# A change to a kernel

A Trainium2 kernel in raw Bass. Each change is traced through the code before it is run; then its result is given, and at the end why.

## The inputs

From the reference program:

~~~python
D_MODEL = 1024
BATCH = 1
SEQ = 256
DEPTH = 2
CHUNK = 64
N_META = 16
Q_BLOCK = 128
EPS = 1e-6
ROPE_THETA = 10000.0
RET_HEADS = 4
RET_QK_DIM = 128
RET_V_DIM = 128
RET_QK_W = RET_HEADS * RET_QK_DIM
RET_WIDTH = RET_HEADS * RET_V_DIM
MLA_HEADS = 4
MLA_NOPE = 128
MLA_ROPE = 64
MLA_V = 128
MLA_Q_RANK = 256
MLA_KV_RANK = 128
MLA_WIDTH = MLA_HEADS * MLA_V
MIX_WIDTH = RET_WIDTH + MLA_WIDTH
IN_SIZES = (RET_QK_W, RET_QK_W, RET_WIDTH, RET_WIDTH, MLA_Q_RANK, MLA_KV_RANK, MLA_ROPE)
D_IN = sum(IN_SIZES)
IN_SPLITS = tuple(int(s) for s in np.cumsum(IN_SIZES)[:-1])
D_FF = 3584
N_EXPERTS = 8
TOP_K = 2
N_DENSE = (DEPTH + 1) // 2
N_MOE = DEPTH // 2
kernel_name = "hybrid_retention_mla_moe_chunk_causal"
_drawn_inputs = setup_inputs
def setup_inputs(seed: int = 0) -> dict:
    key = jax.random.key(seed)
    ks = jax.random.split(key, 24)
    f32 = jnp.float32
    def nrm(k, shape, fan_in):
        return jax.random.normal(k, shape, f32) * (fan_in ** -0.5)
    def gain(k, shape):
        return 1.0 + 0.02 * jax.random.normal(k, shape, f32)
    return {
        "x": jax.random.normal(ks[0], (BATCH, SEQ, D_MODEL), f32),
        "meta_tokens": jax.random.normal(ks[1], (N_META, D_MODEL), f32),
        "attn_norm": gain(ks[2], (DEPTH, D_MODEL)),
        "w_in": nrm(ks[3], (DEPTH, D_MODEL, D_IN), D_MODEL),
        "q_norm": gain(ks[4], (DEPTH, MLA_Q_RANK)),
        "w_uq": nrm(ks[5], (DEPTH, MLA_Q_RANK, MLA_HEADS * (MLA_NOPE + MLA_ROPE)), MLA_Q_RANK),
        "kv_norm": gain(ks[6], (DEPTH, MLA_KV_RANK)),
        "w_ukv": nrm(ks[7], (DEPTH, MLA_KV_RANK, MLA_HEADS * (MLA_NOPE + MLA_V)), MLA_KV_RANK),
        "ret_out_gain": gain(ks[8], (DEPTH, RET_WIDTH)),
        "mla_out_gain": gain(ks[9], (DEPTH, MLA_WIDTH)),
        "w_out": nrm(ks[10], (DEPTH, MIX_WIDTH, D_MODEL), MIX_WIDTH),
        "ffn_norm": gain(ks[11], (DEPTH, D_MODEL)),
        "dense_w_gate": nrm(ks[12], (N_DENSE, D_MODEL, D_FF), D_MODEL),
        "dense_w_up": nrm(ks[13], (N_DENSE, D_MODEL, D_FF), D_MODEL),
        "dense_w_down": nrm(ks[14], (N_DENSE, D_FF, D_MODEL), D_FF),
        "router_w": nrm(ks[15], (N_MOE, D_MODEL, N_EXPERTS), D_MODEL),
        "moe_w_gate": nrm(ks[16], (N_MOE, N_EXPERTS, D_MODEL, D_FF), D_MODEL),
        "moe_w_up": nrm(ks[17], (N_MOE, N_EXPERTS, D_MODEL, D_FF), D_MODEL),
        "moe_w_down": nrm(ks[18], (N_MOE, N_EXPERTS, D_FF, D_MODEL), D_FF),
        "final_norm": gain(ks[19], (D_MODEL,)),
    }
def setup_inputs(seed=0):
    import zlib
    import numpy as np
    out = dict(_drawn_inputs(seed))
    spreads = {}
    factors = {'ret_out_gain': 4.641, 'final_norm': 8.163, 'q_norm': 3.572, 'ffn_norm': 3.396}
    for name, (base, spread) in spreads.items():
        noise = np.random.default_rng([zlib.crc32(name.encode()), seed]).standard_normal(out[name].shape)
        drawn = base * np.exp(spread * noise) if base else spread * noise
        out[name] = __import__('jax').numpy.asarray(drawn.astype(out[name].dtype))
    for name, factor in factors.items():
        out[name] = (out[name] * factor).astype(out[name].dtype)
    return out
~~~

## The kernel

This version passes the check below. Parts that the changes do not touch are left out, as marked.

~~~python
from contextlib import ExitStack
import numpy as np
import concourse.bass as bass
from concourse import mybir
F32 = mybir.dt.float32
F32R = mybir.dt.float32r
I32 = mybir.dt.int32
ALU = mybir.AluOpType
ACT = mybir.ActivationFunctionType
AX = mybir.AxisListType
P = 128
D = 1024
DK = D // P
META = 16
FRAMES = 256
L = META + FRAMES
CHUNK = 64
EPS = 1e-6
HEADS = 4
QR, KVR = 256, 128
ROPE = 64
SCALE = (P + ROPE) ** -0.5
DFF = 3584
EXPERTS = 8
CAP = 128
BIG = 1e30
SCRATCH = 13632
GAIN_AT = 10144
# ... lines 29 to 37 left out
CHUNKS = DFF // 256
FFN_UNITS = 3 * CHUNKS
# ... lines 40 to 44 left out
ROUNDS = FRAMES // CAP
PASSES = ROUNDS * EXPERTS
SLOT_COLS = PASSES + 1
# ... lines 48 to 50 left out
C_ID = 4 * L
C_TRI, C_IOTA = C_ID + P, C_ID + 2 * P
# ... lines 53 to 81 left out
SPLIT_OF = {}
# ... lines 83 to 86 left out
MOE_SPLIT = len(SPLIT_OF)
UNIT_OF = {v: k for k, v in SPLIT_OF.items()} | {MOE_SPLIT + n: MOE_AT + n for n in range(AHEAD)}
def build(nc, stream, h0, gains, router_w, fnorm, consts, out):
    with ExitStack() as ctx:
        def sb(name, shape, dt=F32):
            return ctx.enter_context(nc.sbuf_tensor(name, shape, dt))
        def sem(name):
            return ctx.enter_context(nc.semaphore(name))
# ... lines 95 to 99 left out
        sq3 = sq[:, :].rearrange("p (k t) -> p k t", k=8)
        scratch = sb("scratch", [P, SCRATCH])
        parts = sb("parts", [P, 24 * L], F32R)
        half_a, half_b, half_c = [
            [parts[:, a:a + 4 * L].rearrange("p (k t) -> p k t", k=4) for a in (at, at + 4 * L)] for at in (0, 8 * L, 16 * L)]
        ad = parts[:, 16 * L:24 * L].rearrange("p (b f t) -> p b f t", b=4, f=2)
        ad_hi, ad_lo = [ad[:, 0], ad[:, 1]], [ad[:, 2], ad[:, 3]]
        rows_in_halves = [(half_b, half_c), (half_b, half_a), (half_b, half_a)]
# ... lines 108 to 113 stand in the diff
        c_sb = sb("c_sb", [P, C_COLS])
        rw_sb = sb("rw_sb", [P, DK, EXPERTS])
        rw_gain = sb("rw_gain", [P, DK, EXPERTS])
        ones = sb("ones", [P, P])[:, :]
        warm = sb("warm", [P, 1])
        eps_sb = sb("eps_sb", [P, 1])
        nmx = sb("nmx", [P, HEADS, 3])
        sums = sb("sums", [P, HEADS, 3])
# ... lines 122 to 125 left out
        slot_gate = sb("slot_gate", [P, SLOT_COLS + 1, 1])
        tok_pair = sb("tok_pair", [P, 4, 2], I32)
        tok_slot = sb("tok_slot", [P, 4], I32)
        hn_rows = nc.dram_tensor("hn_rows", (FRAMES, D), F32).ap()
        acc_rows = nc.dram_tensor("acc_rows", (FRAMES + CAP, D), F32).ap()
        slot_rows = nc.dram_tensor("slot_rows", (P * SLOT_COLS, 2), I32).ap()
        at = [0]
        def carve(n):
            a = scratch[:, at[0]:at[0] + n]
            at[0] += n
            assert at[0] <= SCRATCH, at[0]
            return a
        def carve3(a, b):
            return carve(a * b).rearrange("p (a b) -> p a b", a=a)
        qT, kT, rg = carve3(HEADS, L), carve3(HEADS, L), carve3(HEADS, L)
        qn, kn = carve3(HEADS, L), carve3(HEADS, L)
        rv, vm = carve3(3, 512), carve3(3, 512)
        qpe, kpe, ckv, cq = carve3(2, L), carve(L), carve(L), carve3(2, L)
        raw = carve3(3, L)
        turned = rg[:, 0:3, :]
        rot = carve(L)
        std = carve3(HEADS, L)
        STx, STy = carve3(2, DECAY), carve3(2, L)
        at[0] = 0
        a_dense, sil_dense = carve3(2, L), carve3(2, L)
        at[0] = 0
        acc = carve3(2, D)
# ... lines 153 to 160 stand in the diff
        logit, sel, gate = carve3(2, EXPERTS), carve3(2, EXPERTS), carve3(2, EXPERTS)
        cmp_a, cmp_b = carve3(2 * EXPERTS, EXPERTS), carve3(2 * EXPERTS, EXPERTS)
        rank = carve3(2, EXPERTS)
# ... lines 164 to 170 stand in the diff
        gain_row = scratch[:, GAIN_AT:GAIN_AT + D]
        x_rows = scratch[:, GAIN_AT + D:GAIN_AT + 2 * D]
        place = scratch[:, GAIN_AT + 2 * D:GAIN_AT + 2 * D + 2 * EXPERTS].rearrange("p (t e) -> p t e", t=2)
        placed = scratch[:, GAIN_AT + 2 * D + 16:GAIN_AT + 2 * D + 32].rearrange("p (t e) -> p t e", t=2)
        slot_f = scratch[:, GAIN_AT + 2 * D + 32:GAIN_AT + 2 * D + 36].rearrange("p (t i) -> p t i", t=2)
        slot_up = scratch[:, GAIN_AT + 2 * D + 36:GAIN_AT + 2 * D + 40].rearrange("p (t i) -> p t i", t=2)
        fn_sb = scratch[:, GAIN_AT + 2 * D + 40:GAIN_AT + 3 * D + 40]
        bank = [ctx.enter_context(nc.psum_tensor(f"bank{i}", [P, 512], F32)) for i in range(8)]
        slot_in = [sem(f"slot_in{i}") for i in range(MOE_SLOTS)]
        direct_used, split_hi, split_lo, w_used = sem("direct_used"), sem("split_hi"), sem("split_lo"), sem("w_used")
        af_ready, mixf_ready, mix_hi = sem("af_ready"), sem("mixf_ready"), sem("mix_hi")
        first_in, first_hi, first_lo = sem("first_in"), sem("first_hi"), sem("first_lo")
        row_hi, row_ready, sq_summed, mla_read = sem("row_hi"), sem("row_ready"), sem("sq_summed"), sem("mla_read")
        eps_ready, mean_ready, mean_rooted = sem("eps_ready"), sem("mean_ready"), sem("mean_rooted")
        g_done, g_scaled, rg_scaled = sem("g_done"), sem("g_scaled"), sem("rg_scaled")
        a_hi_ready = sem("a_hi_ready")
        const_in, fn_in, out_stored = sem("const_in"), sem("fn_in"), sem("out_stored")
        x_in, gains_in, rw_in = [sem(f"x_in{q}") for q in range(4)], sem("gains_in"), sem("rw_in")
        round_shifted = sem("round_shifted")
        gain_in, rw_ready, tok_sum, tok_std, tokhn_ready = (
            sem("gain_in"), sem("rw_ready"), sem("tok_sum"), sem("tok_std"), sem("tokhn_ready"))
        pack_ready, tok_square = sem("pack_ready"), sem("tok_square")
        ones_set = sem("ones_set")
        sq_ready, ms_done, std_ready, h_added = sem("sq_ready"), sem("ms_done"), sem("std_ready"), sem("h_added")
        out_done, out_free = sem("out_done"), sem("out_free")
        rot_ready, rope_done = sem("rot_ready"), sem("rope_done")
        c_ready = sem("c_ready")
        sc_done, sc_free, p1_ready, exp_done, p2_ready = (
            sem("sc_done"), sem("sc_free"), sem("p1_ready"), sem("exp_done"), sem("p2_ready"))
        pt_done, pt_free, rs_done, decayed = sem("pt_done"), sem("pt_free"), sem("rs_done"), sem("decayed")
        silu_g, mix_ready, wo_done = sem("silu_g"), sem("mix_ready"), sem("wo_done")
        gu_done, silu_done, a_ready, d_done = sem("gu_done"), sem("silu_done"), sem("a_ready"), sem("d_done")
        link_sem = sem("vector_link")
        lg_done, sel_ready, pos_done = sem("lg_done"), sem("sel_ready"), sem("pos_done")
        gexp_in, gexp_out = sem("gexp_in"), sem("gexp_out")
        tok_done, tok_free = sem("tok_done"), sem("tok_free")
        rounds_ready = sem("rounds_ready")
        e_gu, e_silu, e_a = sem("e_gu"), sem("e_silu"), sem("e_a")
        e_af, at_done, e_ahi, e_xhi, y_zero = sem("e_af"), sem("at_done"), sem("e_ahi"), sem("e_xhi"), sem("y_zero")
        ye_ready, sc_out, acc_added = sem("ye_ready"), sem("sc_out"), sem("acc_added")
        gwt_done, gwt_ready, g_ready, gt_done, xg_ready = (
            sem("gwt_done"), sem("gwt_ready"), sem("g_ready"), sem("gt_done"), sem("xg_ready"))
        table_set, table_out, slot_ready, pair_ready, slot_out, table_in = (
            sem("table_set"), sem("table_out"), sem("slot_ready"), sem("pair_ready"), sem("slot_out"), sem("table_in"))
        gates_ready, hn_out, rows_in, rows_set = sem("gates_ready"), sem("hn_out"), sem("rows_in"), sem("rows_set")
# ... lines 216 to 221 stand in the diff
        def gain(c):
            return g_sb[:, c:c + 1]
        def slot(unit):
            return ring[:, unit % SLOTS, :]
        def moe_slot(m):
            s = m % MOE_SLOTS
            return ring[:, s, :] if s < SLOTS else hT[:, :, :].rearrange("p k t -> p (k t)")[:, 0:UNIT]
# ... lines 229 to 253 left out
        def _(sp):
            def load(n, cols=UNIT):
                if n >= SLOTS:
                    old = n - SLOTS
                    if is_direct(old):
                        sp.wait_ge(direct_used, DIRECT_OF[old] + 1)
                    else:
                        sp.wait_ge(split_lo, SPLIT_OF[old] + 1)
                sp.dma_start(ring[:, n % SLOTS, 0:cols], stream[n, :, 0:cols]).then_inc(slot_in[n % SLOTS], 16)
            sp.dma_start(g_sb[:, :], gains).then_inc(gains_in, 16)
            def load_rows(q):
                sp.dma_start(hT[:, 2 * q:2 * q + 2, :], h0[:, 2 * q:2 * q + 2, :]).then_inc(x_in[q], 16)
            def load_half(j):
                c = slice(j * UNIT // 2, (j + 1) * UNIT // 2)
                sp.dma_start(ring[:, 0, c], stream[0, :, c]).then_inc(slot_in[0] if j else first_in, 16)
# ... lines 269 to 275 left out
            sp.dma_start(c_sb[:, :], consts).then_inc(const_in, 16)
            load(2)
            sp.dma_start(rw_sb[:, :, :], router_w).then_inc(rw_in, 16)
            for n in range(3, MOE_AT):
                b = n - ATTN1_AT if n >= ATTN1_AT else n
                load(n, used_cols.get(b, UNIT) if b < ATTN_UNITS else UNIT)
                if n == ATTN1_AT + U_T2:
                    sp.wait_ge(rope_done, 2 * N_ROPES)
                    sp.dma_start(gain_row, fnorm[:, 1, :]).then_inc(gain_in, 16)
            def load_round(r):
                with sp.Fori(0, EXPERTS) as e:
                    it = r * EXPERTS + e
                    for m in range(FFN_UNITS):
                        if m == SLOTS:
                            sp.wait_ge(tok_free, 4)
                        before = SLOTS if 2 <= m < SLOTS else MOE_SLOTS
                        sp.wait_ge(split_lo, it * FFN_UNITS + (MOE_SPLIT + m - before + 1))
                        sp.dma_start(moe_slot(m), stream[e * FFN_UNITS + (MOE_AT + m), :, :]).then_inc(slot_in[m % MOE_SLOTS], 16)
            sp.wait_ge(direct_used, len(DIRECT_OF))
            load_round(0)
            sp.wait_ge(rounds_ready, 1)
            rounds = sp.value_load(rounds_sb[0:1, 0:1], min_val=1, max_val=2)
            with sp.If(rounds > 1):
                with sp.Fori(1, rounds) as r:
                    load_round(r)
            with sp.Else():
                sp.nop()
# ... lines 303 to 312 stand in the diff
            nc.gpsimd.memset(eps_sb[:], EPS).then_inc(ones_set, 1)
            nc.gpsimd.memset(nmx[:], 0.0).then_inc(ones_set, 1)
            nc.gpsimd.memset(sums[:], 1.0).then_inc(ones_set, 1)
            pool.wait_ge(gains_in, 16)
            pool.wait_ge(rw_in, 16)
            g = g_sb[:, G_FFN + DK:G_FFN + 2 * DK].unsqueeze(2).to_broadcast([P, DK, EXPERTS])
            nc.gpsimd.tensor_tensor(rw_gain[:, :, :], rw_sb[:, :, :], g, ALU.mult).then_inc(rw_ready, 1)
            nc.gpsimd.iota(slot_sb[:, :, 0:1], [[0, SLOT_COLS]], base=FRAMES, channel_multiplier=1).then_inc(table_set, 1)
# ... lines 321 to 323 left out
            nc.gpsimd.memset(slot_gate[:, 0:1, :], 0.0).then_inc(table_set, 1)
# ... lines 325 to 328 left out
            pool.dma_start(acc_rows[FRAMES:FRAMES + CAP, :], c_sb[:, 0:D]).then_inc(acc_out, 16)
# ... lines 330 to 332 left out
            pool.dma_start(fn_sb, fnorm[:, 0, :]).then_inc(fn_in, 16)
# ... lines 334 to 345 left out
            nc.gpsimd.tensor_copy(slot_gate[:, 1:SLOT_COLS + 1, :], slot_sb[:, :, 1:2].bitcast(F32)).then_inc(gates_ready, 1)
            pool.wait_ge(gates_ready, 1)
            pool.dma_start(acc_rows[0:FRAMES, :].rearrange("(t p) d -> p t d", t=2), acc[:, :, :]).then_inc(acc_out, 16)
            pool.wait_ge(rows_set, 1)
            pool.wait_ge(hn_out, 16)
            def rows_of(n):
                pool.indirect_dma_start(
                    out=x_rows, out_offset=None, in_=hn_rows,
                    in_offset=bass.IndirectOffsetOnAxis(ap=slot_sb[:, n, 0:1], axis=0),
                    bounds_check=FRAMES - 1, oob_is_err=False).then_inc(rows_in, 16)
            def add_rows(n):
                pool.indirect_dma_start(
                    out=acc_rows, out_offset=bass.IndirectOffsetOnAxis(ap=slot_sb[:, n, 0:1], axis=0),
                    in_=ye, in_offset=None, compute_op=ALU.add).then_inc(acc_out, 16)
            def passes(first):
                for n in range(first, first + EXPERTS):
                    pool.wait_ge(gt_done, 2 * n + 2)
                    rows_of(n + 1)
                    if n:
                        pool.wait_ge(ye_ready, n + 1)
                        add_rows(n - 1)
            def take_back(count):
                pool.wait_ge(acc_out, 32 + 16 * (count - 1))
                pool.dma_start(acc[:, :, :], acc_rows[0:FRAMES, :].rearrange("(t p) d -> p t d", t=2)).then_inc(acc_in, 16)
            passes(0)
            pool.wait_ge(rounds_ready, 1)
            rounds = pool.value_load(rounds_sb[0:1, 0:1], min_val=1, max_val=ROUNDS)
# ... lines 373 to 378 left out
        def _(pe):
# ... lines 380 to 386 left out
            def mm(dst, lhsT, rhs, start, stop, inc=None):
                return release(nc.tensor.matmul(dst, lhsT, rhs, start=start, stop=stop), inc)
            def turn(dst, src, inc=None):
                n = src.shape[0]
                return release(nc.tensor.transpose(dst, src, ident[0:n, 0:n]), inc)
# ... lines 392 to 395 left out
            def keep_clock(count, b=6):
                for _ in range(count):
                    mm(bank[b][:, 0:P], ones, ones, True, True)
# ... lines 399 to 627 left out
            def dense():
                def gate_up(c):
                    for j, kind in enumerate("gu"):
# ... lines 631 to 644 left out
                        used_up.append((w_used, 1))
                        if first:
                            square_sum(1)
                def down(c):
# ... lines 649 to 658 left out
                    used_up.append((w_used, 1))
# ... lines 660 to 664 left out
            def routing():
# ... lines 666 to 668 left out
                mm(b[:, 0:8], tri, sel[:, 0, :], True, True)
                mm(b[:, 8:16], ones, sel[:, 0, :], True, False)
                mm(b[:, 8:16], tri, sel[:, 1, :], False, True)
                mm(b[:, 16:24], ones, sel[:, 0, :], True, False)
                mm(b[:, 16:24], ones, sel[:, 1, :], False, True, pos_done)
            def gather_first():
                pe.wait_ge(tok_free, 4)
                pe.wait_ge(g_ready, 1)
                for d in range(DK):
                    if d % 4 == 0:
                        pe.wait_ge(tokhn_ready, 2 * (d // 4) + 2)
                    for t in range(2):
                        mm(bank[7 - d // 4][:, (d % 4) * CAP:(d % 4 + 1) * CAP], hn_tok[:, t, d * P:(d + 1) * P],
                           G[:, t, :], t == 0, t == 1, gt_done if d % 4 == 3 and t == 1 else None)
            def turn_rows(it):
                pe.wait_ge(rows_in, it * 16 + 16)
# ... lines 685 to 700 stand in the diff
                    pe.wait_ge(split_lo, it * FFN_UNITS + (m + 1))
                    return w_hi[:, m % HSLOTS, :], w_lo[:, m % HSLOTS, :]
                def into(kind, c):
                    dst = bank[(0 if kind == "g" else 2) + c % 2]
                    for i in range(2):
                        w = [x.rearrange("p (k c) -> p k c", k=4) for x in ready((kind, c, i))]
                        for kk in range(4):
# ... lines 708 to 711 left out
                        used_up.append((w_used, 1))
                def turn_hidden(c):
                    pe.wait_ge(e_af, it * MOE_CHUNKS + c + 1)
                    for f in range(4):
                        turn(bank[6 if c < MOE_CHUNKS - 1 else 3][:, f * CAP:(f + 1) * CAP], a_moe[:, f * P:(f + 1) * P],
                             at_done if f == 3 else None)
                def down(c):
                    for i in range(2):
# ... lines 720 to 725 left out
                        for ff in range(2):
                            f = 2 * i + ff
                            a = [x[c % 2][:, f * CAP:(f + 1) * CAP] for x in (ae_hi, ae_lo)]
                            for half in range(2):
                                end = c == MOE_CHUNKS - 1 and f == 3
                                mm3(bank[4 + half][:, :], a, [x[:, ff, half * 512:(half + 1) * 512] for x in w],
                                    c == 0 and f == 0, end, w_used if end and half == 1 else None)
                        if not (c == MOE_CHUNKS - 1 and i == 1):
                            used_up.append((w_used, 1))
                pe.wait_ge(xg_ready, it + 1)
# ... lines 736 to 742 left out
                down(MOE_CHUNKS - 1)
                assert not used_up
            pe.wait_ge(ones_set, 4)
            keep_clock(24)
            attention(0)
            dense()
            attention(1)
# ... lines 750 to 761 stand in the diff
            def high(n):
                arrived(act, UNIT_OF[n])
                if n >= HSLOTS:
                    act.wait_ge(w_used, n - HSLOTS + 1)
                A(w_hi[:, n % HSLOTS, :], slot(UNIT_OF[n]), ACT.Copy).then_inc(split_hi, 1)
            def high_half(j):
                act.wait_ge(slot_in[0] if j else first_in, 16)
                c = slice(j * UNIT // 2, (j + 1) * UNIT // 2)
                A(w_hi[:, 0, c], ring[:, 0, c], ACT.Copy).then_inc(split_hi if j else first_hi, 1)
            def row_high(n, k):
# ... lines 772 to 777 left out
                A(row(n, k)[0], hT[:, k, :], ACT.Copy, scale=row_gain(n, k)).then_inc(row_hi, 1)
            def row_square(k):
                A(sq3[:, k, :], hT[:, k, :], ACT.Square).then_inc(sq_ready, 1)
            def row_root(n):
                act.wait_ge(ms_done, n + 1)
                A(std[:, 3, :], norm_bank(n)[:, 0:L], ACT.Sqrt, bias=eps_sb[:, 0:1], scale=1.0 / D).then_inc(std_ready, 1)
            def rows(n, late=(), mid=()):
# ... lines 785 to 797 left out
                A(warm[:, :], eps_sb[:, :], ACT.Sqrt)
            def attention(layer):
# ... lines 800 to 804 left out
                def keep(name, dst, rows=P, cols=L):
                    A(dst, src(name, rows, cols), ACT.Copy).then_inc(out_free, 1)
                def keep_square(name, dst, sq_dst):
                    s = src(name)
                    A(dst, s, ACT.Copy)
                    A(sq_dst, s, ACT.Square).then_inc(out_free, 1)
                def mean(name, dst, n):
                    A(dst, src(name), ACT.Copy, scale=1.0 / n).then_inc(out_free, 1)
                def root(name, dst, n):
                    A(dst, src(name), ACT.Sqrt, bias=eps_sb[:, 0:1], scale=1.0 / n).then_inc(out_free, 1)
                def keep_raw(name):
# ... lines 816 to 819 left out
                    half = ROPE // 2 if "pe" in name else P // 2
# ... lines 821 to 825 left out
                def exps(h):
                    act.wait_ge(p1_ready, HEADS * layer + h + 1)
                    p = p_of(h)
                    for t, (rows, c0, c1) in enumerate([(P, 0, META + P), (P, META + P, MASK), (META, MASK, MASK + META)]):
                        x = A(p[0:rows, c0:c1], p[0:rows, c0:c1], ACT.Exp, bias=nmx[0:rows, h, t:t + 1], scale=SCALE,
                              accum_out=sums[0:rows, h, t:t + 1])
                    x.then_inc(exp_done, 1)
                def tables(h):
# ... lines 834 to 836 left out
                    A(STy[0:META, h % 2, :], y[0:META, 0:L], ACT.Copy).then_inc(pt_free, 1)
# ... lines 838 to 842 left out
                A(std[:, 2, :], std[:, 3, :], ACT.Square, scale=EPS ** 0.5).then_inc(eps_ready, 1)
# ... lines 844 to 850 left out
                for name in ROPES[2:9]:
                    keep_raw(name)
                    if name == "q1":
                        act.wait_ge(mean_ready, layer + 1)
                        A(std[:, 0:2, :], std[:, 0:2, :], ACT.Sqrt).then_inc(mean_rooted, 1)
# ... lines 856 to 876 left out
                for name in OUTS[OUTS.index("g0"):]:
# ... lines 878 to 897 left out
                    elif name == "bM3":
                        act.wait_ge(mixf_ready, 5 * layer + 1)
                        A(mla_parts[layer][0], qn[:, :, :], ACT.Copy).then_inc(mix_hi, 1)
# ... lines 901 to 904 left out
                for h in range(HEADS):
                    act.wait_ge(mixf_ready, 5 * layer + 2 + h)
                    A(ret_parts[layer][0][:, h, :], qT[:, h, :], ACT.Copy).then_inc(mix_hi, 1)
            def dense():
                for m, (kind, c) in enumerate(FFN_ORDER):
                    n = SPLIT_OF[DENSE_AT] + m + HSLOTS
                    if kind == "u":
                        act.wait_ge(af_ready, c + 1)
                        A(ad_hi[c % 2], a_dense, ACT.Copy).then_inc(a_hi_ready, 1)
# ... lines 914 to 918 left out
            def turn_copies():
                def copy(n):
                    part, t = n // 2, n % 2
                    A(acc[:, t, part * 512:(part + 1) * 512], bank[4 + n][:, :], ACT.Copy).then_inc(tok_free, 1)
                def square(n):
                    part, t = n // 2, n % 2
                    act.wait_ge(tok_done, n + 1)
                    A(sq[:, n * 512:(n + 1) * 512], bank[4 + n][:, :], ACT.Square,
                      accum_out=dev_tok[:, t, part:part + 1]).then_inc(tok_square, 1)
# ... lines 928 to 934 left out
                A(dev_tok[:, :, 2:3], dev_tok[:, :, 2:3], ACT.Sqrt, bias=eps_sb[:, 0:1], scale=1.0 / D).then_inc(tok_std, 1)
                copy(2)
                copy(3)
            def scatter_copy(it):
                act.wait_ge(w_used, it * FFN_UNITS + MOE_SPLIT)
                act.wait_ge(acc_out, it * 16 + 16)
                A(ye[:, 0:512], bank[4][:, :], ACT.Copy, scale=slot_gate[:, it, :])
                A(ye[:, 512:1024], bank[5][:, :], ACT.Copy, scale=slot_gate[:, it, :]).then_inc(ye_ready, 1)
            def take(n):
                for j in range(2):
                    act.wait_ge(gt_done, n * 2 + j + 1)
                    A(x_hi[:, 4 * j:4 * j + 4, :], bank[7 - j][:, :].rearrange("p (a b) -> p a b", a=4), ACT.Copy).then_inc(e_xhi, 1)
            def expert(it):
                def high_of(m):
                    n = MOE_SPLIT + m
                    act.wait_ge(slot_in[m % MOE_SLOTS], it * (16 * FFN_UNITS // MOE_SLOTS) + moe_arrivals(m))
                    act.wait_ge(w_used, it * FFN_UNITS + (n - HSLOTS + 1))
                    A(w_hi[:, n % HSLOTS, :], moe_slot(m), ACT.Copy).then_inc(split_hi, 1)
                def hidden(c):
                    act.wait_ge(at_done, it * MOE_CHUNKS + c + 1)
                    A(ae_hi[c % 2], bank[6 if c < MOE_CHUNKS - 1 else 3][:, :], ACT.Copy).then_inc(e_ahi, 1)
# ... lines 956 to 970 left out
            A(warm[:, :], eps_sb[:, :], ACT.Sqrt)
# ... lines 972 to 990 left out
            high(MOE_SPLIT - 1)
            for n in range(AHEAD):
                high(MOE_SPLIT + n)
            turn_copies()
            act.wait_ge(gexp_in, 1)
            A(v12[:, :, 2:3], v12[:, :, 2:3], ACT.Exp).then_inc(gexp_out, 1)
            A(warm[:, :], eps_sb[:, :], ACT.Silu)
            take(0)
            act.wait_ge(y_zero, 1)
            act.wait_ge(rounds_ready, 1)
            rounds = act.value_load(rounds_sb[0:1, 0:1], min_val=1, max_val=2)
            with act.Fori(0, rounds) as r:
# ... lines 1003 to 1015 stand in the diff
            chain = [0]
            def link(ins, inc=None):
                if inc is not None:
                    ins.then_inc(inc, 1)
                    dve.wait_ge(inc, 1)
                    return
                chain[0] += 1
                ins.then_inc(link_sem, 1)
                dve.wait_ge(link_sem, chain[0])
            def low(n):
                dve.wait_ge(split_hi, n + 1)
                V.tensor_tensor(w_lo[:, n % HSLOTS, :], slot(UNIT_OF[n]), w_hi[:, n % HSLOTS, :].bitcast(F32),
                                ALU.subtract).then_inc(split_lo, 1)
            def low_half(j):
                dve.wait_ge(split_hi if j else first_hi, 1)
                c = slice(j * UNIT // 2, (j + 1) * UNIT // 2)
                V.tensor_tensor(w_lo[:, 0, c], ring[:, 0, c], w_hi[:, 0, c].bitcast(F32),
                                ALU.subtract).then_inc(split_lo if j else first_lo, 1)
            def row_low(n, k):
                dve.wait_ge(row_hi, n * DK + k + 1)
                high_part, low_part = row(n, k)
                V.scalar_tensor_tensor(out=low_part, in0=hT[:, k, :], scalar=row_gain(n, k), in1=high_part.bitcast(F32),
                                       op0=ALU.mult, op1=ALU.subtract).then_inc(row_ready, 1)
            def sum_squares(n):
                dve.wait_ge(sq_ready, n * DK + DK)
                link(V.tensor_tensor(sq3[:, 0:4, :], sq3[:, 0:4, :], sq3[:, 4:8, :], ALU.add))
                link(V.tensor_tensor(sq3[:, 2:4, :], sq3[:, 0:2, :], sq3[:, 2:4, :], ALU.add))
                V.tensor_tensor(sq3[:, 3, :], sq3[:, 2, :], sq3[:, 3, :], ALU.add).then_inc(sq_summed, 1)
            def row_scale(n):
                dve.wait_ge(std_ready, n + 1)
                link(V.reciprocal(r_row[:, :], std[:, 3, :]))
            def attention(layer):
                u0 = base_of(layer)
                b = SPLIT_OF[u0]
                def rope(r):
# ... lines 1051 to 1059 left out
                    V.tensor_tensor(dst, raw[:, r % 3, :], cos, ALU.mult).then_inc(link_sem, 1)
# ... lines 1061 to 1063 left out
                    V.tensor_tensor(rot, turned[:, r % 3, :], sin, ALU.mult).then_inc(rot_ready, 1)
                    dve.wait_ge(link_sem, chain[0])
                    dve.wait_ge(rot_ready, layer * N_ROPES + r + 1)
                    if name == "kpe":
                        link(V.tensor_tensor(dst, dst, rot, ALU.add))
                        V.tensor_tensor(dst, dst, r_row[:, :], ALU.mult).then_inc(rope_done, 1)
                    else:
                        V.tensor_tensor(dst, dst, rot, ALU.add).then_inc(rope_done, 1)
                def latent_norm():
                    dve.wait_ge(mean_rooted, layer + 1)
                    link(V.reciprocal(std[:, 0:2, :], std[:, 0:2, :]))
                    for x, g, s in [(ckv, G_KV + layer, 0), (cq[:, 0, :], G_Q + 2 * layer, 1), (cq[:, 1, :], G_Q + 2 * layer + 1, 1)]:
                        V.scalar_tensor_tensor(out=x, in0=x, scalar=gain(g), in1=std[:, s, :],
                                               op0=ALU.mult, op1=ALU.mult).then_inc(c_ready, 1)
                def mask_max(h):
# ... lines 1079 to 1086 left out
                    V.tensor_scalar(nmx[:, h, :], nmx[:, h, :], -SCALE, None, ALU.mult).then_inc(p1_ready, 1)
# ... lines 1088 to 1094 left out
                def decay(h):
# ... lines 1096 to 1099 left out
                    V.tensor_tensor(STy[0:META, s, :], bank[5 + 2 * s][0:META, 0:L], t2[0:META, h * L:(h + 1) * L],
                                    ALU.mult).then_inc(decayed, 1)
                def rest(j):
# ... lines 1103 to 1107 left out
                    V.tensor_tensor(dst, full, high_part.bitcast(F32), ALU.subtract).then_inc(mix_ready, 1)
# ... lines 1109 to 1118 left out
                V.tensor_tensor(std[:, 0:2, :], std[:, 0:2, :], std[:, 2:3, :].to_broadcast([P, 2, L]), ALU.add).then_inc(mean_ready, 1)
# ... lines 1120 to 1150 left out
                V.reciprocal(sq3[:, 0, :], sq3[:, 0, :]).then_inc(pack_ready, 1)
# ... lines 1152 to 1154 left out
                V.tensor_tensor(rg[:, 0:3, :], rg[:, 0:3, :], r_row[:, :].unsqueeze(1).to_broadcast([P, 3, L]),
                                ALU.mult).then_inc(rg_scaled, 1)
# ... lines 1157 to 1164 left out
                V.tensor_tensor(rg[:, 3, :], rg[:, 3, :], r_row[:, :], ALU.mult).then_inc(rg_scaled, 1)
                dve.wait_ge(out_free, o_("sR", layer) + 1)
                V.reciprocal(sq3[:, 2, :], sq3[:, 2, :]).then_inc(pack_ready, 1)
# ... lines 1168 to 1174 left out
                for h in range(HEADS):
                    dve.wait_ge(out_free, o_(f"bR{h}", layer) + 1)
                    V.tensor_tensor(qT[:, h, :], qT[:, h, :], std[:, h, :], ALU.mult).then_inc(mixf_ready, 1)
# ... lines 1178 to 1181 left out
                for d in range(DK):
# ... lines 1183 to 1186 left out
                    V.tensor_tensor(hT[:, d, p0:L], hT[:, d, p0:L], bank[(d + 4) % 8][:, p0:L], ALU.add).then_inc(h_added, 1)
# ... lines 1188 to 1198 left out
            def dense():
                def add(c, ds):
                    for d in ds:
# ... lines 1202 to 1204 left out
                        V.tensor_tensor(hT[:, d, :], hT[:, d, :], bank[4 + d % 4][:, 0:L], ALU.add).then_inc(h_added, 1)
                for m, (kind, c) in enumerate(FFN_ORDER):
                    n = SPLIT_OF[DENSE_AT] + m + HSLOTS
                    if kind == "g":
                        dve.wait_ge(g_done, c + 1)
                        V.tensor_tensor(sil_dense[:, 0, :], bank[0][:, 0:L], r_row[:, :], ALU.mult)
                        V.tensor_tensor(sil_dense[:, 1, :], bank[1][:, 0:L], r_row[:, :], ALU.mult).then_inc(g_scaled, 1)
                    if kind == "u":
# ... lines 1213 to 1218 left out
                        V.tensor_tensor(a_dense[:, 1, :], bank[3][:, 0:L], sil_dense[:, 1, :], ALU.mult).then_inc(af_ready, 1)
# ... lines 1220 to 1222 left out
                        V.tensor_tensor(ad_lo[c % 2], a_dense, ad_hi[c % 2].bitcast(F32), ALU.subtract).then_inc(a_ready, 1)
# ... lines 1224 to 1227 left out
                for d in range(DK):
                    add(CHUNKS - 1, (d,))
# ... lines 1230 to 1232 left out
            def routing():
                E = EXPERTS
# ... lines 1235 to 1237 left out
                link(x)
                la = logit.unsqueeze(2).to_broadcast([P, 2, E, E])
                lb = logit.unsqueeze(3).to_broadcast([P, 2, E, E])
                low = col(C_LOW, E * E).rearrange("p (a b) -> p a b", a=E).unsqueeze(1).to_broadcast([P, 2, E, E])
                ca, cb = [x.rearrange("p (t a) b -> p t a b", t=2) for x in (cmp_a, cmp_b)]
                V.tensor_tensor(ca, la, lb, ALU.is_gt)
                link(V.tensor_tensor(cb, la, lb, ALU.is_equal))
                link(V.tensor_tensor(cb, cb, low, ALU.mult))
                link(V.tensor_tensor(ca, ca, cb, ALU.add))
                link(V.tensor_reduce(rank, ca, axis=AX.X, op=ALU.add))
                link(V.tensor_scalar(sel, rank, 2.0, None, ALU.is_lt), sel_ready)
                V.tensor_scalar(far, sel, -4096.0, 4096.0, ALU.mult, ALU.add)
                V.tensor_scalar(oh1, rank, 0.0, None, ALU.is_equal)
                link(V.tensor_scalar(oh2, rank, 1.0, None, ALU.is_equal))
                dve.wait_ge(tok_square, 4)
                V.tensor_tensor(dev_tok[:, :, 2:3], dev_tok[:, :, 0:1], dev_tok[:, :, 1:2], ALU.add).then_inc(tok_sum, 1)
                dve.wait_ge(pos_done, 1)
                for t in range(2):
                    x = V.tensor_tensor(route[:, 0:E, t], far[:, t, :], bank[2][:, t * E:(t + 1) * E], ALU.add)
                link(x)
                for t in range(2):
                    x = V.tensor_scalar(G[:, t, :], col(C_IOTA, CAP), route[:, 0, t:t + 1], None, ALU.is_equal)
                x.then_inc(g_ready, 1)
                dve.wait_ge(tok_std, 1)
                link(V.reciprocal(dev_tok[:, :, 3:4], dev_tok[:, :, 2:3]))
                dve.wait_ge(gain_in, 16)
                for half in range(2):
                    dve.wait_ge(tok_free, 2 * half + 2)
                    for t in range(2):
                        s = slice(half * 512, (half + 1) * 512)
# ... lines 1268 to 1273 stand in the diff
                    link(V.tensor_reduce(v12[:, :, i:i + 1], gate, axis=AX.X, op=ALU.add))
                link(V.tensor_tensor(v12[:, :, 2:3], v12[:, :, 1:2], v12[:, :, 0:1], ALU.subtract))
# ... lines 1276 to 1281 stand in the diff
                for i, oh in ((0, oh1), (1, oh2)):
                    link(V.tensor_tensor(placed, oh, place, ALU.mult))
                    link(V.tensor_reduce(slot_f[:, :, i:i + 1], placed, axis=AX.X, op=ALU.add))
                link(V.tensor_scalar(slot_up, slot_f, float(CAP * SLOT_COLS), float(EXPERTS - CAP * SLOT_COLS), ALU.is_ge, ALU.mult))
                V.tensor_tensor(tok_slot[:, :].rearrange("p (t i) -> p t i", t=2), slot_f, slot_up, ALU.add).then_inc(slot_ready, 1)
                dve.wait_ge(gexp_out, 1)
                link(V.tensor_scalar(v12[:, :, 3:4], v12[:, :, 2:3], 1.0, None, ALU.add))
                link(V.reciprocal(v12[:, :, 3:4], v12[:, :, 3:4]))
                link(V.tensor_tensor(v12[:, :, 2:3], v12[:, :, 2:3], v12[:, :, 3:4], ALU.mult))
                pair_gate = tok_pair[:, :, 1:2].bitcast(F32).rearrange("p (t i) n -> p t i n", t=2)
                V.tensor_copy(pair_gate[:, :, 0, :], v12[:, :, 3:4])
                V.tensor_copy(pair_gate[:, :, 1, :], v12[:, :, 2:3]).then_inc(pair_ready, 1)
            def take(n):
                for j in range(2):
                    dve.wait_ge(e_xhi, n * 2 + j + 1)
                    d = slice(4 * j, 4 * j + 4)
                    x = V.tensor_tensor(x_lo[:, d, :], bank[7 - j][:, :].rearrange("p (a b) -> p a b", a=4),
                                        x_hi[:, d, :].bitcast(F32), ALU.subtract)
# ... lines 1300 to 1306 stand in the diff
                def low_of(m):
                    n = MOE_SPLIT + m
                    dve.wait_ge(split_hi, it * FFN_UNITS + (n + 1))
                    V.tensor_tensor(w_lo[:, n % HSLOTS, :], moe_slot(m), w_hi[:, n % HSLOTS, :].bitcast(F32),
                                    ALU.subtract).then_inc(split_lo, 1)
                def hidden(c):
                    dve.wait_ge(e_ahi, it * MOE_CHUNKS + c + 1)
                    V.tensor_tensor(ae_lo[c % 2], bank[6 if c < MOE_CHUNKS - 1 else 3][:, :], ae_hi[c % 2].bitcast(F32),
                                    ALU.subtract).then_inc(e_a, 1)
                low_of(AHEAD)
                for m, (kind, c, i) in enumerate(MOE_ORDER[:-1]):
                    if (kind, i) == ("u", 1):
                        dve.wait_ge(e_silu, it * MOE_CHUNKS + c + 1)
                        V.tensor_tensor(a_moe, bank[2 + c % 2][:, :], sil_moe, ALU.mult).then_inc(e_af, 1)
# ... lines 1321 to 1328 left out
            link(V.memset(rot, 0.0))
# ... lines 1330 to 1343 left out
            sum_squares(2)
            low(SPLIT_OF[ATTN1_AT] + 2)
            attention(1)
            routing()
            dve.wait_ge(rounds_ready, 1)
            rounds = dve.value_load(rounds_sb[0:1, 0:1], min_val=1, max_val=2)
            with dve.Fori(0, rounds) as r:
                with dve.Fori(0, EXPERTS) as e:
# ... lines 1352 to 1371 stand in the diff
    pos = np.arange(L, dtype=f)
    def angles(dim):
        inv = f(10000.0) ** (-np.arange(0, dim, 2, dtype=f) / f(dim))
        ang = (pos[:, None] * inv[None, :]).astype(f)
        return np.cos(ang).astype(f).T, np.sin(ang).astype(f).T
    c = np.zeros((P, C_COLS), f)
    cos, sin = angles(P)
    c[:, C_COS:C_COS + L], c[:, C_SIN:C_SIN + L] = np.tile(cos, (2, 1)), np.concatenate([-sin, sin])
# ... lines 1380 to 1383 left out
    c[:, C_IOTA:C_IOTA + CAP] = np.arange(CAP)
    c[:, C_LOW:C_PACK] = np.tril(np.ones((EXPERTS, EXPERTS)), -1).ravel()
# ... lines 1386 to 1462 left out
~~~

## The check

Each version is built for the chip and then run in the instruction-level simulator with its race detector on. The run must end, and the outputs must be finite and agree with the reference within bounds. A version can fail by a data race, a semaphore race, a deadlock, NaN or inf, wrong values, a read of memory that it has not written, or a refusal by the build. The simulator fills memory that was never written with NaN and refuses most reads of bytes that still belong to an earlier tile. The race detector takes semaphore waits and drains, with what follows from them, as order. Queue order serves between TensorE's matmuls and transposes, except in the row-tile case below; on another engine it does not order a compute instruction's write after an earlier compute instruction's read, whatever the distance. It also counts as data races, when nothing orders them, two engines on one PSUM bank and 32-partition quadrant, reads included; two matmuls from different row tiles of one tiling mode into one bank and quadrant; and two Pool instructions in which different Q7 cores both read or both write the same 16 partitions, the cores being counted from each operand's start partition. A wait on an engine's compute instruction covers its earlier compute instructions. Most reads of SBUF or PSUM bytes last written under another tensor's name are refused, padding included.

## Change 1, to the kernel above

~~~diff
--- before.py
+++ after.py
@@ -108,6 +108,8 @@
         mla_parts, ret_parts = [half_a, half_c], [half_c, half_a]
         x_hi = parts[:, 0:DK * CAP].rearrange("p (k c) -> p k c", k=DK)
         x_lo = parts[:, DK * CAP:2 * DK * CAP].rearrange("p (k c) -> p k c", k=DK)
+        y_hi, y_lo = [parts[:, a * D:(a + 1) * D] for a in (4, 5)]
+        into_tokens = parts[:, 6 * D:6 * D + FRAMES]
         ae = parts[:, 2 * DK * CAP:4 * DK * CAP].rearrange("p (b n) -> p b n", b=4)
         ae_hi, ae_lo = [ae[:, 0, :], ae[:, 1, :]], [ae[:, 2, :], ae[:, 3, :]]
         g_sb = sb("g_sb", [P, G_COLS])
@@ -153,8 +155,8 @@
         hn_tok = carve3(2, D)
         sil_moe, a_moe = carve(512), carve(512)
         ye = carve(D)
-        G = carve3(2, CAP)
-        GWT = carve(FRAMES)
+        G, G_last = carve3(2, CAP), carve3(2, CAP)
+        graded = carve(512)
         route = carve3(EXPERTS, 2)
         nxt = carve(2)
         far = carve3(2, EXPERTS)
@@ -164,7 +166,7 @@
         oh1, oh2 = carve3(2, EXPERTS), carve3(2, EXPERTS)
         v12 = carve3(2, 4)
         cnt = carve(4)
-        fin = carve3(2, 2)
+        fin = carve3(2, 4)
         res = carve3(2, D)
         dev_tok = carve3(2, 4)
         assert at[0] <= GAIN_AT
@@ -216,6 +218,8 @@
         acc_out, acc_in = sem("acc_out"), sem("acc_in")
         e_link = sem("expert_link")
         fsq, fstd, res_ready = sem("final_squares"), sem("final_std"), sem("res_ready")
+        y_hi_ready, y_lo_ready, fin_eps, fin_scale = sem("y_hi_ready"), sem("y_lo_ready"), sem("fin_eps"), sem("fin_scale")
+        graded_ready, last_half = sem("graded_ready"), sem("last_half")
         def col(c, n=P):
             return c_sb[:, c:c + n]
         ident, tri = col(C_ID), col(C_TRI)
@@ -303,10 +307,13 @@
             for m in range(AHEAD):
                 sp.wait_ge(split_lo, rounds * (EXPERTS * FFN_UNITS) + (MOE_SPLIT + m - MOE_SLOTS + 1))
                 sp.dma_start(moe_slot(m), stream[MOE_AT + m, :, :]).then_inc(slot_in[m % MOE_SLOTS], 16)
-            for j in range(2):
-                sp.wait_ge(res_ready, j + 1)
-                sp.dma_start(out[j * P:(j + 1) * P, :], res[:, j, :]).then_inc(out_stored, 16)
-            sp.wait_ge(out_stored, 32)
+            sp.wait_ge(res_ready, 1)
+            sp.dma_start(out[0:P, :], res[:, 0, :]).then_inc(out_stored, 16)
+            sp.wait_ge(res_ready, 2)
+            sp.dma_start(out[P:2 * P, 0:512], res[:, 1, 0:512]).then_inc(out_stored, 16)
+            sp.wait_ge(last_half, 1)
+            sp.dma_start(out[P:2 * P, 512:D], res[:, 1, 512:D]).then_inc(out_stored, 16)
+            sp.wait_ge(out_stored, 48)
         @block.gpsimd
         def _(pool):
             nc.gpsimd.memset(ones, 1.0).then_inc(ones_set, 1)
@@ -685,16 +692,21 @@
                 for d in range(DK):
                     turn(bank[7 - d // 4][:, (d % 4) * CAP:(d % 4 + 1) * CAP], x_rows[:, d * P:(d + 1) * P],
                          gt_done if d % 4 == 3 else None)
-            def scatter_last(its):
-                pe.wait_ge(xg_ready, its + 1)
+            def turn_last():
                 pe.wait_ge(g_ready, 2)
                 for t in range(2):
-                    turn(bank[7][:, t * P:(t + 1) * P], G[:, t, :], gwt_done if t else None)
+                    turn(bank[3][:, t * P:(t + 1) * P], G_last[:, t, :], gwt_done if t else None)
                 pe.wait_ge(gwt_ready, 1)
-                pe.wait_ge(ye_ready, its + 1)
-                for j in range(4):
-                    t, half = j // 2, j % 2
-                    mm(bank[j][:, :], GWT[:, t * P:(t + 1) * P], ye[:, half * 512:(half + 1) * 512], True, True, sc_out)
+            def scatter_last():
+                keep_clock(4, 3)
+                for half in range(2):
+                    c = slice(half * 512, (half + 1) * 512)
+                    pe.wait_ge(y_hi_ready, half + 1)
+                    for t in range(2):
+                        mm(bank[2 * half + t][:, :], into_tokens[:, t * P:(t + 1) * P], y_hi[:, c], True, False)
+                    pe.wait_ge(y_lo_ready, half + 1)
+                    for t in range(2):
+                        mm(bank[2 * half + t][:, :], into_tokens[:, t * P:(t + 1) * P], y_lo[:, c], False, True, sc_out)
             def expert(it):
                 def ready(key):
                     m = MOE_SPLIT + MOE_ORDER.index(key)
@@ -750,12 +762,13 @@
             routing()
             keep_clock(8, 3)
             gather_first()
+            turn_last()
             pe.wait_ge(rounds_ready, 1)
             rounds = pe.value_load(rounds_sb[0:1, 0:1], min_val=1, max_val=2)
             with pe.Fori(0, rounds) as r:
                 with pe.Fori(0, EXPERTS) as e:
                     expert(r * EXPERTS + e)
-            scatter_last(rounds * EXPERTS)
+            scatter_last()
         @block.scalar
         def _(act):
             A = nc.scalar.activation
@@ -1003,13 +1016,26 @@
                 with act.Fori(0, EXPERTS) as e:
                     expert(r * EXPERTS + e)
             its = rounds * EXPERTS
-            scatter_copy(its)
+            act.wait_ge(w_used, its * FFN_UNITS + MOE_SPLIT)
+            for half in range(2):
+                A(y_hi[:, half * 512:(half + 1) * 512], bank[4 + half][:, :], ACT.Copy,
+                  scale=slot_gate[:, its, :]).then_inc(y_hi_ready, 1)
             A(warm[:, :], eps_sb[:, :], ACT.Sqrt)
+            def square(n):
+                half, t = n // 2, n % 2
+                c = slice(half * 512, (half + 1) * 512)
+                act.wait_ge(acc_added, n + 1)
+                A(res[:, t, c], acc[:, t, c], ACT.Square, scale=D ** -0.5, accum_out=fin[:, t, half:half + 1]).then_inc(fsq, 1)
+            square(0)
+            square(1)
             for t in range(2):
-                act.wait_ge(acc_added, 2 * t + 2)
-                A(res[:, t, :], acc[:, t, :], ACT.Square, accum_out=fin[:, t, 0:1]).then_inc(fsq, 1)
-                act.wait_ge(fsq, t + 1)
-                A(fin[:, t, 1:2], fin[:, t, 0:1], ACT.Sqrt, bias=eps_sb[:, 0:1], scale=1.0 / D).then_inc(fstd, 1)
+                square(2 + t)
+                act.wait_ge(fsq, 3 + t)
+                act.wait_ge(fin_eps, t + 1)
+                A(fin[:, t, 3:4], fin[:, t, 1:2], ACT.Sqrt, bias=fin[:, t, 2:3]).then_inc(fstd, 1)
+            act.wait_ge(graded_ready, 1)
+            act.wait_ge(fin_scale, 2)
+            A(res[:, 1, 512:D], graded, ACT.Copy, scale=fin[:, 1, 3:4]).then_inc(last_half, 1)
         @block.vector
         def _(dve):
             V = nc.vector
@@ -1268,6 +1294,11 @@
                         V.scalar_tensor_tensor(out=hn_tok[:, t, s], in0=acc[:, t, s], scalar=dev_tok[:, t, 3:4],
                                                in1=gain_row[:, s], op0=ALU.mult, op1=ALU.mult).then_inc(tokhn_ready, 1)
                 link(V.tensor_reduce(cnt[:, 0:1], bank[2][:, 16:24], axis=AX.X, op=ALU.max))
+                link(V.tensor_scalar(cnt[:, 1:2], cnt[:, 0:1], float(CAP), -float(CAP), ALU.is_gt, ALU.mult))
+                link(V.tensor_scalar(nxt, route[:, EXPERTS - 1, :], cnt[:, 1:2], None, ALU.add))
+                for t in range(2):
+                    x = V.tensor_scalar(G_last[:, t, :], col(C_IOTA, CAP), nxt[:, t:t + 1], None, ALU.is_equal)
+                x.then_inc(g_ready, 1)
                 V.tensor_scalar(rounds_sb[:, 0:1], cnt[:, 0:1], float(CAP), 1.0, ALU.is_gt, ALU.add).then_inc(rounds_ready, 1)
                 for i, oh in ((0, oh1), (1, oh2)):
                     link(V.tensor_tensor(gate, oh, logit, ALU.mult))
@@ -1276,6 +1307,8 @@
                 V.tensor_tensor(v12[:, :, 2:3], v12[:, :, 2:3], dev_tok[:, :, 3:4], ALU.mult).then_inc(gexp_in, 1)
                 link(V.memset(bank[4][:, :], 0.0))
                 V.memset(bank[5][:, :], 0.0).then_inc(y_zero, 1)
+                dve.wait_ge(gwt_done, 1)
+                V.tensor_copy(into_tokens, bank[3][:, 0:FRAMES]).then_inc(gwt_ready, 1)
                 take(0)
                 link(V.scalar_tensor_tensor(out=place, in0=route[:, 0:E, 0:2].rearrange("p e t -> p t e"), scalar=float(SLOT_COLS),
                                        in1=col(C_IOTA, E).unsqueeze(1).to_broadcast([P, 2, E]), op0=ALU.mult, op1=ALU.add))
@@ -1300,7 +1333,7 @@
                 x.then_inc(xg_ready, 1)
             def add_out(j):
                 dve.wait_ge(sc_out, j + 1)
-                t, half = j // 2, j % 2
+                half, t = j // 2, j % 2
                 a = acc[:, t, half * 512:(half + 1) * 512]
                 V.tensor_tensor(a, a, bank[j][:, :], ALU.add).then_inc(acc_added, 1)
             def expert(it):
@@ -1352,20 +1385,28 @@
                     expert(r * EXPERTS + e)
                 V.tensor_scalar(route[:, :, 0:2], route[:, :, 0:2], -float(CAP), None, ALU.add).then_inc(round_shifted, 1)
                 dve.wait_ge(round_shifted, r + 1)
-            link(V.tensor_scalar(nxt, route[:, EXPERTS - 1, :], float(CAP), None, ALU.add))
-            for t in range(2):
-                x = V.tensor_scalar(G[:, t, :], col(C_IOTA, CAP), nxt[:, t:t + 1], None, ALU.is_equal)
-            x.then_inc(g_ready, 1)
-            dve.wait_ge(gwt_done, 1)
-            V.tensor_copy(GWT, bank[7][:, 0:FRAMES]).then_inc(gwt_ready, 1)
+            its = rounds * EXPERTS
+            for half in range(2):
+                c = slice(half * 512, (half + 1) * 512)
+                dve.wait_ge(y_hi_ready, half + 1)
+                V.scalar_tensor_tensor(out=y_lo[:, c], in0=bank[4 + half][:, :], scalar=slot_gate[:, its, :],
+                                       in1=y_hi[:, c].bitcast(F32), op0=ALU.mult, op1=ALU.subtract).then_inc(y_lo_ready, 1)
             dve.wait_ge(acc_in, 16)
-            for j in range(4):
-                add_out(j)
             dve.wait_ge(fn_in, 16)
+            add_out(0)
+            add_out(1)
+            dve.wait_ge(fsq, 2)
+            V.tensor_scalar(fin[:, :, 2:3], fin[:, :, 0:1], EPS, None, ALU.add).then_inc(fin_eps, 2)
+            add_out(2)
+            add_out(3)
+            dve.wait_ge(acc_added, 4)
+            V.tensor_tensor(graded, acc[:, 1, 512:D], fn_sb[:, 512:D], ALU.mult).then_inc(graded_ready, 1)
             for t in range(2):
                 dve.wait_ge(fstd, t + 1)
-                link(V.reciprocal(fin[:, t, 1:2], fin[:, t, 1:2]))
-                V.scalar_tensor_tensor(out=res[:, t, :], in0=acc[:, t, :], scalar=fin[:, t, 1:2], in1=fn_sb[:, :],
+                V.reciprocal(fin[:, t, 3:4], fin[:, t, 3:4]).then_inc(fin_scale, 1)
+                dve.wait_ge(fin_scale, t + 1)
+                c = slice(0, 512 if t else D)
+                V.scalar_tensor_tensor(out=res[:, t, c], in0=acc[:, t, c], scalar=fin[:, t, 3:4], in1=fn_sb[:, c],
                                        op0=ALU.mult, op1=ALU.mult).then_inc(res_ready, 1)
 def _tables():
     f = np.float32
~~~

### Trace

1. The hunks, in order.
- parts: new names `y_hi`, `y_lo` (columns 4096..6143) and `into_tokens` (6144..6399), all F32R.
- scratch: `G_last` (256 columns) and `graded` (512) are added, `GWT` (256) goes, and `fin` grows from 4 to 8 columns.
- semaphores: six new ones.
- SP: three output stores, with `out_stored` reaching 48.
- PE: `turn_last` runs before the rounds on bank 3; `scatter_last` is now a two-part split into banks 0..3.
- ACT: `y_hi` copies, four half squares, two roots, and a last scaled copy.
- DVE: `G_last` in routing, `into_tokens` before `take(0)`, `y_lo` after the loop, a new tail.

2. Where do the new parts views lie? `parts` has 24·272 = 6528 columns. `x_hi` is 0..1023, `x_lo` 1024..2047, and `ae` runs 2·1024 to 4·1024, i.e. 2048..4095. `y_hi` is 4096..5119, `y_lo` 5120..6143, `into_tokens` 6144..6399, which is inside 6528. No MoE buffer printed occupies 4096 and up. The earlier users are `half_b` (2176..4351), `half_c` (4352..6527) and `ad`.

3. Does the early write of `into_tokens` in routing meet a late reader of `half_c`? Columns 6144..6399 belong to `half_c[1]`, used by attention(1) as `mla_parts[1] = half_c` and `rows_in_halves`; PE reads them in the output projection. DVE has waited for `gwt_done`, an increment of a PE compute instruction issued after attention(1), and a wait on an engine's compute instruction covers its earlier compute instructions. DVE writes of those parts fed the PE reads. That closes.

4. Scratch space: −256 + 256 + 512 + 4 = +516 columns. `assert at[0] <= GAIN_AT` needs the carves to fit 10144. Printed carves: acc 2048, hn_tok 2048, sil_moe and a_moe 1024, ye 1024, G and G_last 512, graded 512, giving 7168. Then route 16, nxt 2, far 16, logit/sel/gate 48, cmp_a/cmp_b 256, rank 16, oh1/oh2 32, v12 8, cnt 4, fin 8, res 2048, dev_tok 8. Sum: 7168 + 2462 = 9630. That is below 10144, so it fits by 514 columns.

5. `turn_last` on bank 3. The order on PE is `routing()`, `keep_clock(8, 3)`, `gather_first()`, `turn_last()`. Bank 3 takes warm-up matmuls, then two transposes of 128 columns. `ident` and `G_last` are F32 and the output is fp32, as the old turn had. `gather_first` writes banks 7 and 6. The next writer of bank 3 is `expert(0)`, whose up part with c = 1 goes to bank 2 + c % 2. DVE reads bank 3 in `V.tensor_copy(into_tokens, bank[3][:, 0:FRAMES])` before `take(0)`, whose last op increments `xg_ready`; `expert` begins with `pe.wait_ge(xg_ready, it + 1)`. That wait covers the copy. PE also waits `gwt_ready` >= 1 in `turn_last`.

6. Is there a cycle through that PE wait? PE blocks on `g_ready` 2, then `gwt_ready`. DVE reaches the second `g_ready` after `tokhn_ready` writes, then `rounds_ready`, then `gate`, v12, `gexp_in`, memsets of banks 4 and 5, then `gwt_done`. The memsets need `tok_free` 2, already waited. `gather_first` needs `tok_free`, `g_ready` 1 and `tokhn_ready`, all earlier on DVE. Nothing on DVE before the copy waits for `xg_ready` or `gt_done`. The ACT `gexp_out` wait comes later. No cycle.

7. Is `g_ready` ambiguous? `G` increments it to 1, `G_last` to 2. PE waits 1 in `gather_first`, 2 in `turn_last`; single incrementer, in order on DVE. Sound.

8. Is the selection of `G_last` right? Before, `nxt = route[7] + 128` after `rounds` shifts of −128, so route − 128(rounds − 1). Now `cnt[1] = (cnt > 128)·(−128)`, so 0 for one round and −128 for two. Equal. `cnt[:, 1:2]` as scalar is linked before `nxt`, and `nxt` before G_last. `rounds_sb` still reads cnt[0]. `cnt[0:1]` comes from bank 2, waited by `pos_done`. These match.

9. What does `into_tokens` hold, and is it legal? It is a 0/1 matrix, exact in F32R. The matmul `lhsT` is `into_tokens` [128 slots, 128 tokens], `rhs` `y_hi` [128, 512], both F32R. Each `bank[2 * half + t]` is one bank of 512 fp32. Product hi + lo restores the value. PSUM flags: hi has start=True, lo has start=False; banks 2·half + t differ, so the two open groups occupy different banks.

10. `keep_clock(4, 3)` in `scatter_last` writes bank 3 after the last expert. Who else reads bank 3? ACT and DVE `hidden(6)` at c == MOE_CHUNKS − 1 read bank 3 for `ae_hi` and `ae_lo`; PE's `down(MOE_CHUNKS - 1)` needs `ae_lo`, so through `e_a` those reads precede (the wait stands in omitted lines). The last `a_moe` read of bank 3 or 2 precedes `e_af`. Banks 0 and 1 were read by the silu before `e_silu`, then `e_af`. Banks 0..3 are free.

11. `y_hi` on ACT: `act.wait_ge(w_used, its * FFN_UNITS + MOE_SPLIT)` is the same count `scatter_copy` used; it covers the last `down`. The `w_used` wait covers earlier PE instructions. `y_hi` reads banks 4 and 5 with `slot_gate[:, its, :]`, a register index. `slot_gate` was waited by earlier `scatter_copy` through `acc_out`? Pool writes columns 1 on, then waits `gates_ready`, then issues the acc_rows store. `scatter_copy(it)` waits `acc_out` >= it·16 + 16; with the table rows store of 16 first, at it = 0 the wait needs only 16, and at it = 1 it needs 32, which covers the store issued after `gates_ready`. With its = 8, `scatter_copy(7)` already passed. ACT is ordered. DVE reads `slot_gate[:, its, :]` after `y_hi_ready`, which follows on ACT. Sound.

12. `scatter_copy(its)` used to produce the last `ye_ready`; does Pool still count it? Pool in `passes`: at n, waits `ye_ready` n + 1 and adds n − 1. For n = 7 it adds slot 6 after `ye_ready` 8. `expert` calls `scatter_copy(it)` at it 0..its−1, giving 8 in one round: it = 0 copies the zeroed bank under `slot_gate` column 0, it = 7 holds pass 6. Pool adds rows 0..6, pass 7 is the final one on PE. `ye_ready` reaches its, and Pool's printed waits ask at most its. `take_back` waits 32 + 16·(count − 1), which is 7 adds. Sound.

13. Banks 4 and 5: ACT reads each half, then DVE reads after `y_hi_ready`. At half = 1 ACT reads bank 5 while DVE reads bank 4. Different banks. PE does not write 4 or 5 afterwards.

14. Races of ACT against DVE in the tail: DVE `add_out(2)` reads bank 2 and writes `acc[:, 0, 512:]`; ACT squares `acc[:, 0, 0:512]`. Disjoint. PE writing bank 1 while DVE reads 0 is disjoint. `scatter_last` half 0 waits `y_hi_ready` 1, but `mm` on bank 2 in half 1 waits nothing from DVE and needs nothing.

15. `add_out(j)` now uses half = j // 2, t = j % 2, and bank j = 2·half + t. Matches. `acc_added` n + 1 on ACT: square(n) has the same map. `sc_out` increments once per closing matmul, four in all.

16. `fin` columns: square(0), square(1) accumulate `fin[:, t, 0]`. `dve.wait_ge(fsq, 2)`, then column 2 = column 0 + EPS, `then_inc(fin_eps, 2)`: one compute instruction incrementing by 2. ACT waits `fin_eps` t + 1, i.e. 1, then 2. As a build question this is the only unusual increment that the change adds. The Trainium skill's overview page lists increments of 16 for DMA and of 1 for compute, as a rule of use; `then_inc` takes an amount argument, and 2 is a plain count. Both waits are met together by the one instruction that wrote both rows, so there is no ambiguity of value. The builder's tolerance is not shown and leaves some risk.

17. Is the root's arithmetic the same? Squares use `scale=D ** -0.5`, so each accumulator holds the half sum divided by 1024. Root argument: `fin[:, t, 1] + fin[:, t, 2]` = second half + first half + EPS. It needs column 1, covered by `fsq` >= 3 + t, incremented by square(2 + t), and column 2, covered by `fin_eps`. DVE waited `fsq` 2 before reading column 0. Correct.

18. Who overwrites `res`? Squares write `res` as waste. DVE writes `res[:, 0, 0:1024]` after `fstd` 1, which follows square(0) and square(2) on ACT, and `res[:, 1, 0:512]` after `fstd` 2, which follows square(1). ACT's final copy into `res[:, 1, 512:D]` follows its own `fsq` 4 wait, so the square(3) write is ordered. `graded` is read after `graded_ready`, and `fin[:, 1, 3]` after `fin_scale` 2. The reciprocal in place follows `fstd`; its reader waits `fin_scale`. Each ends closed.

19. DVE's own chains: `graded` reads `acc[:, 1, 512:D]` after `acc_added` 4; the t loop follows too. `fn_sb` waits `fn_in` 16, `acc` waits `acc_in` 16. PE waits on nothing later than these, and ACT's later waits, `graded_ready` and `fin_scale`, need from ACT only its own earlier squares and roots, so the tail has no cycle.

20. The stores: rows 0..127 after `res_ready` 1, the first half of the rest after 2, the last half after `last_half`. Together they cover `out`, three times 16 is 48, and only the full sum is waited.

21. Do the moved scratch carves overlap something live? `dev_tok` now lies at 9622..9629, inside the old `cq` (9600..10143), and `res` at 7574..9621. ACT's first write to `dev_tok` waits `tok_done`, a PE increment after attention(1)'s reads of `cq`. `G_last` at 6400..6655 lies in the old `rv`, read only by earlier PE matmuls that `pos_done` covers.

22. Weighing: no race, cycle or value change was found. The riskiest new access is the early bank 3 read for `into_tokens` beside the experts' bank 3 writes; `pe.wait_ge(xg_ready, it + 1)` after `take(0)` closes it. The remaining doubt is the increment by 2 and the unseen lines. The forecast is a pass.

Verdict before the run: it passes the check (chance of passing: 84 in 100).

### Result

The version passed the check. It also gave the right result on a Trainium2 chip.

## Why change 1 passed

A near version failed with a data race:

~~~text
PsumBankConflict: PSUM bank conflict (core 0): PE WRITE(bank6) and the earlier DVE READ(bank6) both use PSUM bank 6, partitions 0-31, and nothing orders them: the earlier instruction is DVE instruction #1058 and engine PE is only synchronized with DVE instructions through #1056.
Prior Instruction I-8811 : DVE TensorTensor wait:S[e_xhi]>=R[DVE_tmp_8808] out=[dt.float32r@parts_set+1536:[[6528, 128], [1, 512]]] in=[dt.float32@bank6_set:[[512, 128], [1, 512]], dt.float32@parts_set+512:[[6528, 128], [1, 512]]] op=AluOpType.subtract  update:S[xg_ready]++1
[cut]
~~~

From that version to this one:

~~~diff
--- before.py
+++ after.py
@@ -699,5 +699,5 @@
                 pe.wait_ge(gwt_ready, 1)
             def scatter_last():
-                keep_clock(4)
+                keep_clock(4, 3)
                 for half in range(2):
                     c = slice(half * 512, (half + 1) * 512)
@@ -1400,4 +1400,5 @@
             add_out(2)
             add_out(3)
+            dve.wait_ge(acc_added, 4)
             V.tensor_tensor(graded, acc[:, 1, 512:D], fn_sb[:, 512:D], ALU.mult).then_inc(graded_ready, 1)
             for t in range(2):
~~~

The likeliest break was the block removed from `scatter_last`. Its `pe.wait_ge(xg_ready, its + 1)` made PE wait for the last `take` before writing PSUM. That `take` reads banks 7 and 6 through `bank[7 - j]`: ACT for `x_hi`, DVE for `x_lo`, whose last subtract increments `xg_ready`. After the change nothing printed in `scatter_last` makes PE wait for it before the warm-up matmuls.

What keeps this version right is `keep_clock(4, 3)`, with the transposes moved to `bank[3]`: PE touches no bank that the last `take` reads. Bank 3's own late readers in `hidden` come before the last `down`, by a wait in left-out lines.

The near version had `keep_clock(4)`, and the default in `def keep_clock(count, b=6)` put the same warm-ups into bank 6. Its message names the pair: PE WRITE(bank6) against the DVE subtract that waits on `e_xhi` and updates `xg_ready`, PE being synchronized only through #1056 while the read is #1058. The other line that differs, `dve.wait_ge(acc_added, 4)`, has no part in this fault: it orders DVE's read of `acc[:, 1, 512:D]` for `graded` after the write in `add_out(3)`, as step 19 notes. In the kernel before the change the removed wait guarded the old transposes into `bank[7]`.

The deciding rule is in the check and in the Trainium skill's PSUM page: two engines on one bank and quadrant must be ordered, and the hardware does not arbitrate.

The trace in hindsight. The forecast was right. Step 10 decided it: it asked who else reads bank 3 after the experts and found the `hidden` reads before the last `down`, resting on an `e_a` wait in left-out lines, and the last `a_moe` read before `e_af`.

It never noted that `pe.wait_ge(xg_ready, its + 1)` went, nor that the last `take` still reads banks 7 and 6, so step 22's "riskiest new access" missed the near version's fault.

Step 3 is false in "used by attention(1) as `mla_parts[1] = half_c` and `rows_in_halves`": of `rows_in_halves` only the first entry holds `half_c`, and the third is `(half_b, half_a)`. Its conclusion stands. Step 14 is false where it says that the `mm` on bank 2 in half 1 "waits nothing from DVE": PE has passed `y_lo_ready` 1, a DVE increment, before half 1, and the closing matmul into bank 2 waits for `y_lo_ready` 2. Nothing is lost by it, since the waits stand in the code and order PE's reads of `y_lo` after DVE's writes.

The result settles step 16's doubt: `then_inc(fin_eps, 2)` was accepted.

To carry over. When a change removes a PE wait together with the block it guarded, list which PSUM banks the other engines may still be reading at that point, and check the bank of every remaining PE write there, default arguments of warm-up helpers included.
